# A change to a kernel

A Trainium2 kernel in raw Bass. Each change is traced through the code before it is run; then its result is given, and at the end why.

## The inputs

From the reference program:

~~~python
D_MODEL = 1024
BATCH = 1
SEQ = 256
DEPTH = 2
PLE_DIM = 256
N_EVEN = (DEPTH + 1) // 2
N_ODD = DEPTH // 2
DA_HEADS = 4
DA_HEAD_DIM = 64
DA_V_DIM = 2 * DA_HEAD_DIM
DA_QK_WIDTH = DA_HEADS * 2 * DA_HEAD_DIM
DA_WIDTH = DA_HEADS * DA_V_DIM
ROPE_THETA = 500000.0
ROT_DIM = DA_HEAD_DIM // 4
Q_BLOCK = 128
SC_WIDTH = 512
SC_WIDTH_CONV = 3
EVEN_IN_WIDTH = 3 * DA_QK_WIDTH // 2 * 2 // 2 * 0 + DA_QK_WIDTH * 2 + DA_WIDTH + 3 * SC_WIDTH
GM_WIDTH = D_MODEL
GM_GROUPS = 8
GM_GROUP_CH = GM_WIDTH // GM_GROUPS
GM_CHUNK = 128
D_FF = 2816
N_EXPERTS = 8
TOP_K = 2
MOE_BLOCK = 256
RMS_EPS = 1e-6
LN_EPS = 1e-5
HEAD_DIM = 64
D_MIX = D_MODEL
N_MIXERS = 4
N_GROUP_HEADS = D_MIX // (N_MIXERS * HEAD_DIM)
QB = 128
NEG = -1e30
TINY = 1e-30
BIG = 1e9
SWA_HEADS = N_GROUP_HEADS
SWA_KV_HEADS = 2
SWA_WINDOW = 128
MLA_HEADS = N_GROUP_HEADS
MLA_Q_RANK = 3 * D_MODEL // 16
MLA_KV_RANK = D_MODEL // 8
MLA_NOPE = 64
MLA_ROPE = 32
MLA_V = 64
ROPE_THETA_2 = 10000.0
NSA_CMP_LEN = 32
def setup_inputs(seed=0):
    out = dict(first_inputs(seed))
    for name, value in second_inputs(seed + 1).items():
        if name != "x":
            out[name + "_2"] = value
    return out
def setup_inputs(seed=0):
    import zlib
    import numpy as np
    out = dict(_drawn_inputs(seed))
    spreads = {}
    factors = {'ln_ple': 3.44,
     'c_ln_b': 4.944,
     'norm_mix_g_2': 8.0,
     'norm_mlp_g_2': 4.542,
     'b_ada_2': 2.674,
     'swa_sinks_2': 28.112,
     'mla_q_norm_g_2': 8.0,
     'mla_kv_norm_g_2': 8.0,
     'nsa_cmp_pos_k_2': 8.0,
     'nsa_cmp_pos_v_2': 31.15,
     'nsa_cmp_k_w1_2': 4.334,
     'nsa_cmp_k_w2_2': 4.198,
     'final_norm_g_2': 8.293}
    for name, (base, spread) in spreads.items():
        noise = np.random.default_rng([zlib.crc32(name.encode()), seed]).standard_normal(out[name].shape)
        drawn = base * np.exp(spread * noise) if base else spread * noise
        out[name] = jnp.asarray(drawn.astype(out[name].dtype))
    for name, factor in factors.items():
        out[name] = (out[name] * factor).astype(out[name].dtype)
    return out
~~~

## The kernel

This version passes the check below. Parts that the changes do not touch are left out, as marked.

~~~python
import math
from contextlib import ExitStack
import numpy as np
import concourse.bass as bass
from concourse import mybir
F32 = mybir.dt.float32
F32R = mybir.dt.float32r
I32 = mybir.dt.int32
U32 = mybir.dt.uint32
ALU = mybir.AluOpType
ACT = mybir.ActivationFunctionType
AX = mybir.AxisListType
P = 128
D = 1024
S = 256
KT = D // P
# ... lines 17 to 43 left out
TAIL = 8
# ... lines 45 to 61 left out
def stream_order():
# ... lines 63 to 65 left out
    for n in range(SLOTS):
        if n in hosts:
            host, first, put = hosts[n], n, 0
        if host is not None:
            l, count = host
            due = ADA_SLOTS * max(0, n - first - 2) // (count - 3)
            order += [("ada", ADA_SLOTS * l + a) for a in range(put, due)]
            put = due
            if n == first + count - 1:
# ... lines 75 to 90 left out
    held, before = {}, []
# ... lines 92 to 133 left out
def score_bank(block_layer, g, i):
    return 0 if block_layer is not None and i <= TAIL else 2 * (g % 2)
# ... lines 136 to 144 left out
def build(nc, a, out):
    stream, consts, pos, lam_in, ln_rows, w_s, sinks, bada_rows, fin_row, x_in = (
        a[n] for n in ("stream", "consts", "pos", "lam", "ln_rows", "w_s", "sinks", "bada_rows", "fin_row", "x"))
    with ExitStack() as ctx:
# ... lines 149 to 152 left out
        ps = ctx.enter_context(nc.psum_tensor("ps", [P, 8, BANK], F32))
# ... lines 154 to 156 left out
        x_hi = sb("x_hi", [P, KT, S], F32R)
        x_lo = sb("x_lo", [P, KT, S], F32R)
# ... lines 159 to 218 left out
        blk_hi, blk_lo = (v[:, 2:4, :].rearrange("p a s -> p (a s)").rearrange("p (v l n) -> p v l n", v=2, n=16)
                          for v in (x_hi, x_lo))
# ... lines 221 to 242 left out
        def bank(b, n=1):
# ... lines 244 to 301 left out
        ple_gated = sem("ple_gated")
# ... lines 303 to 313 left out
        class Pass:
            def __init__(self, name, chunk, landed, hi_ready, lo_ready, done, first_slot):
                self.chunk, self.landed, self.first = chunk, landed, first_slot
# ... lines 317 to 327 left out
                self.hidT_hi = sem(name + "hidT_hi")
                self.hidT_lo = sem(name + "hidT_lo")
                self.y_kept = sem(name + "y_kept")
                self.scattered = sem(name + "scattered")
                self.merged = sem(name + "merged")
        more_landed = [sem(f"more_landed{r}") for r in range(RING)]
        more_hi = sem("more_hi_ready")
        more_lo = sem("more_lo_ready")
        more_done = sem("more_done")
        csilu_ready = sem("csilu_ready")
        squares_ready = sem("squares_ready")
        latsum_ready = sem("latsum_ready")
        latms_ready = sem("latms_ready")
        latroot_ready = sem("latroot_ready")
        latent_ready = sem("latent_ready")
        mlaheads_kept = sem("mlaheads_kept")
        mlakeys_ready = sem("mlakeys_ready")
        kpe_taken = sem("kpe_taken")
        mlarot_ready = sem("mlarot_ready")
        mla_ready = sem("mla_ready")
        cmpblk_ready = sem("cmpblk_ready")
        cmpact_ready = sem("cmpact_ready")
        cmpT_ready = sem("cmpT_ready")
        cmp_ready = sem("cmp_ready")
        cmp_kept = sem("cmp_kept")
        gateT_ready = sem("gateT_ready")
        gates_ready = sem("gates_ready")
        dve_step = sem("dve_step")
        act_step = sem("act_step")
        pool_step = sem("pool_step")
        moe = Pass("moe_", 0, landed, hi_ready, lo_ready, half_done, W_MOE)
        second_pass = Pass("more_", 1, more_landed, more_hi, more_lo, more_done, 0)
        EH = 2 * 3 * J1
        BODY = 2 * EH
        assert BODY // 2 % RING == 0 and BODY % PAIRS == 0
        def merge_bank(e, t):
            return 0 if (e, t) == (NE - 1, 1) else 6
        def overflowing(eng):
            eng.wait_ge(routed, 1)
            return eng.value_load(most_i[0:1, 0:1], min_val=0, max_val=S) > P
        def bc(ap, n):
            return ap.unsqueeze(2).broadcast_to([ap.shape[0], ap.shape[1], n])
        def rep(ap, n):
            return ap.unsqueeze(1).broadcast_to([ap.shape[0], n, ap.shape[1]])
        block = ctx.enter_context(nc.Block())
        @block.sync
        def _(sp):
            sp.dma_start(resid[:, :, :], x_in.rearrange("(b p) n -> p b n", p=P)).then_inc(resid_in, 16)
            def refill(start, end):
                for q in range(start, end):
                    if q >= RING:
                        kind, n = ORDER[q - RING]
                        sp.wait_ge({"work": lo_ready, "ada": folded}[kind], 2 * (n + 1))
                    sp.dma_start(ring[:, q % RING, :], stream[q]).then_inc(landed[q % RING], 16)
            after_moe = PLACE["work", W_PLE1]
            refill(0, after_moe)
            with sp.If(overflowing(sp)):
                sp.wait_ge(lo_ready, 2 * W_PLE1)
                for i, n in enumerate(slots_by_expert()):
                    if i >= RING:
                        sp.wait_ge(more_lo, 2 * (i + 1 - RING))
                    sp.dma_start(ring[:, i % RING, :], stream[PLACE["work", n]]).then_inc(more_landed[i % RING], 16)
                sp.wait_ge(more_lo, 2 * len(slots_by_expert()))
            refill(after_moe, len(ORDER))
            for t in range(QB):
                sp.wait_ge(out_ready, t + 1)
                sp.dma_start(out[t * P:(t + 1) * P, :], rows[:, t, :]).then_inc(out_done, 16)
            sp.wait_ge(out_done, 16 * QB)
        @block.tensor
        def _(pe):
            def half_slot(m, shape):
                pe.wait_ge(lo_ready, m + 1)
                return [w.rearrange("p (k n) -> p k n", k=shape) for w in half_buffer(m)]
            def product(out_, lhs, rhs, start, stop):
                pe.matmul(out_, lhs[0], rhs[0], start=start, stop=False)
# ... lines 403 to 408 stand in the diff
                    c = slice(f * P, (f + 1) * P)
                    if k == 4:
                        return pe.transpose(at, rows[:, t, c], ident)
                    src = rows if k == 6 else resid
                    return pe.matmul(at, src[:, t, c], diag[:, t, :], start=True, stop=True)
                def scaled(t):
                    if k == 4:
# ... lines 416 to 421 stand in the diff
                scaled(1)
                for f in range(KT):
                    if f == 4:
                        for late in range(4, KT):
                            turn(0, late)
                    last = turn(1, f)
                    if f % 2:
                        last.then_inc(rowsT_ready, 1)
                if k != 4:
                    unsplit[0] = KT * NORM_AT[k]
            def x_tile(k):
                if unsplit[0] is not None:
                    pe.wait_ge(normed, unsplit[0] + k + 1)
                    if k == KT - 1:
                        unsplit[0] = None
            def feature_tile(m, b, i):
                w = half_slot(m, KT)
                for k in range(KT):
                    x_tile(k)
                    last = product(ps[:, b, i * S:(i + 1) * S], [v[:, k, :] for v in w],
                                   (x_hi[:, k, :], x_lo[:, k, :]), k == 0, k == KT - 1)
                last.then_inc(half_done, 1)
            def tiles(n0, count, job0, fresh, first=0):
                for s in range(first, count):
                    if s >= 4 or not fresh:
                        pe.wait_ge(projT_kept, job0 + s - 3)
                    for i in range(2):
                        feature_tile(2 * (n0 + s) + i, s % 4, i)
            row_end = [None]
            def row_tile(m, lhs, b0, start, stop):
                w = half_slot(m, 1)
                for t in range(QB):
                    row_part(w, t, lhs, b0, start, stop)
                    if t == 1:
                        row_end[0].then_inc(half_done, 1)
            def row_part(w, t, lhs, b0, start, stop):
                for h in range(2):
                    row_end[0] = product(ps[:, b0 + 2 * t + h, :], [v[:, t * P:(t + 1) * P] for v in lhs],
                                            [v[:, 0, h * BANK:(h + 1) * BANK] for v in w], start, stop)
            def last_rows(m, lhs, b0, start):
                w = [half_slot(m + n, 1) for n in range(len(lhs))]
                for t in range(QB):
                    for n in range(len(lhs)):
                        row_part(w[n], t, lhs[n], b0, start and n == 0, n == len(lhs) - 1)
                        if t == 1:
                            row_end[0].then_inc(half_done, 1)
                    if t == 0:
                        row_end[0].then_inc(first_rows, 1)
            def row_product(n0, b0, branch=False):
                whole = KT - 3 if branch else KT
                for k in range(whole):
                    x_tile(k)
                    row_tile(2 * n0 + k, (x_hi[:, k, :], x_lo[:, k, :]), b0, k == 0, k == KT - 1)
                if branch:
                    last_rows(2 * n0 + whole, [(x_hi[:, k, :], x_lo[:, k, :]) for k in range(whole, KT)], b0, False)
            def value_rows(n0):
                for k in range(KT):
                    if k % 2 == 0:
                        w = half_slot(2 * n0 + k // 2, 2)
                    for t in range(QB):
                        last = product(ps[:, 4 + t, :], [v[:, k, t * P:(t + 1) * P] for v in (x_hi, x_lo)],
                                       [v[:, k % 2, :] for v in w], k == 0, k == KT - 1)
                    if k % 2:
                        last.then_inc(half_done, 1)
            def cat_transpose(tiles_):
                for t in range(QB):
                    for half in range(tiles_ // 4):
                        for i in range(4):
                            f = 4 * half + i
                            last = pe.transpose(ps[:, 4 + 2 * t + half, i * P:(i + 1) * P],
                                                rows[:, t, f * P:(f + 1) * P], ident)
                        last.then_inc(catT_ready, 1)
            def attention_parts(layer):
                groups = attention_groups(layer)
                base = GROUP_BASE[0 if layer is None else layer + 1]
                def scores(i):
                    kind, qb, hg = groups[i]
                    g = base + i
                    b = score_bank(layer, g, i)
                    if layer is not None and 1 <= i <= TAIL:
                        pe.wait_ge(max_ready, g)
                    elif i >= 2:
                        pe.wait_ge(max_ready, g - 1)
                    kw = NCMP if kind == "nsac" else P * (qb + 1)
                    qs = slice(qb * P, (qb + 1) * P)
                    for u in range(4):
                        if kind == "diff":
                            r, h = 64 * (u // 2), 2 * hg + u % 2
                            q, k = zqk[r:r + 64, h, qs], zqk[r:r + 64, 4 + h, 0:kw]
                        elif kind == "swa":
                            r = 64 * (u // 2)
                            q, k = zT[r:r + 64, T_SWAQ + u % 2, qs], zT[r:r + 64, T_SWAK, 0:kw]
                        elif kind == "moba":
                            r = 64 * (u // 2)
                            q, k = zT[r:r + 64, T_MOBQ + u % 2, qs], zT[r:r + 64, T_MOBK + u % 2, 0:kw]
                        elif kind == "mla":
                            q, k = qm[:, u, qs], km[:, u, 0:kw]
                        else:
                            r = 64 * (u // 2)
                            q = zT[r:r + 64, T_NSAQ + u % 2, qs]
                            k = {"nsac": kcmp[r:r + 64, 0:NCMP], "nsas": zT[r:r + 64, T_KS, 0:kw],
                                 "nsaw": zT[r:r + 64, T_KW, 0:kw]}[kind]
                        last = pe.matmul(ps[:, b + u // 2, (u % 2) * S:(u % 2) * S + kw], q, k,
                                         start=True, stop=True)
                    last.then_inc(scores_ready, 1)
                def transposes(i):
                    kind, qb, hg = groups[i]
                    g = base + i
                    pe.wait_ge(exp_ready, g + 1)
                    pe.wait_ge(probT_kept, g)
                    nkb = 1 if kind == "nsac" else qb + 1
                    kp = NCMP if kind == "nsac" else P
                    for u in range(4):
                        for kb in range(nkb):
                            n = u * nkb + kb
                            last = pe.transpose(ps[0:kp, 4 + n // 4, (n % 4) * P:(n % 4 + 1) * P],
                                                score[:, g % 2, u, kb * P:kb * P + kp], ident)
                    last.then_inc(probT_ready, 1)
                def mix(i):
                    kind, qb, hg = groups[i]
                    g = base + i
                    pe.wait_ge(probT_kept, g + 1)
                    if layer is not None:
                        if i >= 1:
                            pe.wait_ge(mixed_kept, g)
                    elif i >= 2:
                        pe.wait_ge(mixed_kept, g - 1)
                    nkb = 1 if kind == "nsac" else qb + 1
                    kp = NCMP if kind == "nsac" else P
                    vw = P if kind == "diff" else 64
                    for u in range(4):
                        o = head_of(kind, u)
                        for kb in range(nkb):
                            if kind == "diff":
                                h = 2 * hg + u % 2
                                v = v1[:, kb, h * P:(h + 1) * P]
                            elif kind == "swa":
                                v = v2[:, kb, (o // 2) * 64:(o // 2) * 64 + 64]
                            elif kind == "nsas":
                                v = v2[:, kb, 128:192]
                            elif kind == "nsaw":
                                v = v2[:, kb, 192:256]
                            elif kind == "moba":
                                v = v2[:, kb, 256 + o * 64:256 + o * 64 + 64]
                            elif kind == "mla":
                                v = vm[:, kb, o * 64:o * 64 + 64]
                            else:
                                v = vcmp[0:kp, :]
                            last = pe.matmul(ps[:, mix_bank(layer, g), o * vw:(o + 1) * vw],
                                             probT[0:kp, g % 2, u * nkb + kb, :], v,
# ... lines 572 to 591 stand in the diff
                    pe.wait_ge(hid_ready, ready(j - 2))
                for s, b in enumerate(banks):
                    for i in range(2):
                        feature_tile(2 * (n + s) + i, b, i)
            def down(n, j, ready, first, final):
                pe.wait_ge(hid_ready, ready(j))
                lhs = [[v[:, j % 2, kk * S:(kk + 1) * S] for v in (h_hi, h_lo)] for kk in range(2)]
                if final:
                    last_rows(2 * n, lhs, 4, False)
                    return
                for kk in range(2):
                    row_tile(2 * n + kk, lhs[kk], 4, first and kk == 0, False)
            def swiglu(n0):
                n = n0
                def ready(j):
                    return j + 1
                for j in range(J1 + 1):
                    if j < J1:
                        up(n, [2 * (j % 2), 2 * (j % 2) + 1], j, ready)
                        n += 2
                    if j >= 1:
                        down(n, j - 1, ready, j == 1, j == J1)
                        n += 1
            def ada_columns(l, p0):
                for part in (p0, p0 + 1):
                    for f in range(KT):
                        c = KT * part + f
                        last = pe.matmul(ps[:, COLUMN_BANK[l][p0 // 2], c:c + 1], acc[:, part, f * P:(f + 1) * P], ones[:, 0:1],
                                         start=True, stop=True)
                last.then_inc(ada_summed, 1)
            def ada_gates(banks):
                for n in range(4):
                    pe.matmul(ps[:, banks[n], :], ones[:, :], acc[:, 4 + n // 2, n % 2 * BANK:(n % 2 + 1) * BANK],
                              start=True, stop=True).then_inc(gates_summed, 1)
            pe.wait_ge(consts_in, 16)
            pe.wait_ge(consts_made, 1)
            rowsT(0)
            tiles(W_QK, 4, 0, True)
            tiles(W_BCH, 1, 4, False)
            pe.wait_ge(projT_kept, 4)
            pe.wait_ge(tables_in, 16)
            for t in range(8):
                last = pe.matmul(ps[:, 4 + t // 2, (t % 2) * S:(t % 2 + 1) * S], col("rot0"), zqk[:, t, :],
                                 start=True, stop=True)
            last.then_inc(rot_ready, 1)
            tiles(W_BCH, 6, 4, False, 1)
            pe.wait_ge(roped, 1)
            value_rows(W_V)
            pe.wait_ge(projT_kept, 10)
            pe.wait_ge(vrows_kept, 1)
            parts = attention_parts(None)
            parts[0](0)
            parts[0](1)
            attention_rest(parts, 0, 4)
            pe.wait_ge(heads_ready, 1)
            cat_transpose(4)
            pe.wait_ge(catT_kept, 2)
            pe.wait_ge(conv_ready, 1)
            row_product(W_OUT0, 4, branch=True)
            rowsT(1)
            swiglu(W_FFN0)
            def ple(layer, n0):
                row_product(n0, 0)
                pe.wait_ge(ple_split, layer + 1)
                last_rows(2 * (n0 + 4), [[v[:, 0, k * S:(k + 1) * S] for v in (h_hi, h_lo)] for k in range(2)], 4, True)
            pe.wait_ge(folded, 2 * ADA_SLOTS)
            ada_gates((0, 1, 2, 3))
            rowsT(2)
            pe.wait_ge(gates_kept, 4)
            ple(0, W_PLE0)
            pe.wait_ge(ple_gated, 4)
            ada_columns(0, 0)
            ada_columns(0, 2)
            rowsT(3)
            pe.wait_ge(ada_taken, 2)
# ... lines 667 to 704 left out
            def moe_up(m, k0, s, c0):
                w = half_slot(m, 2)
                for i in range(2):
                    k = k0 + i
                    last = product(ps[:, s % 2, :], [v[:, k, c0:c0 + P] for v in (x_hi, x_lo)],
# ... lines 710 to 764 left out
                    moe_up(2 * (n + 1) + h, 4 + 2 * h, s, c0)
                if s >= 1:
                    moe_down(s - 1)
            def more_experts(w):
                gather(w, 1)
                with pe.Fori(0, NE // 2) as turn:
                    for x in range(2):
                        expert(w, turn, x)
            def expert(w, turn_, x):
                def e(per, plus):
                    return turn_ * (2 * per) + (x * per + plus)
                pe.wait_ge(w.gathered_lo, e(2, 2))
                def weights(i, k):
                    pe.wait_ge(w.lo_ready, turn_ * BODY + (2 * w.first + x * EH + i + 1))
                    return [v[:, (x * EH + i) % PAIRS, :].rearrange("p (k n) -> p k n", k=k) for v in (w_hi, w_lo)]
                def up(i, b, k0):
                    for h in range(2):
                        m = weights(2 * i + h, 2)
                        for k in range(2):
                            kk = k0 + 2 * h + k
                            last = product(ps[:, b, :], [v[:, kk, 0:P] for v in (x_hi, x_lo)],
                                           [v[:, k, :] for v in m], kk == 0, kk == KT - 1)
                        last.then_inc(w.done, 1)
                def turn(j):
                    pe.wait_ge(w.hid_ready, e(J1, j + 1))
                    for i in range(2):
                        c = 256 * (j % 2) + i * P
                        last = pe.transpose(ps[:, 2, c:c + P], hid_rows[:, j % 2, i * P:(i + 1) * P], ident)
                    last.then_inc(w.hidT_ready, 1)
                def down(i, j):
                    pe.wait_ge(w.hidT_lo, e(J1, j + 1))
                    for kk in range(2):
                        m = weights(2 * i + kk, 1)
                        for h in range(2):
                            last = product(ps[:, 4 + h, :], [v[:, j % 2, kk * P:(kk + 1) * P] for v in (h_hi, h_lo)],
                                           [v[:, 0, h * BANK:(h + 1) * BANK] for v in m],
                                           j == 0 and kk == 0, j == J1 - 1 and kk == 1)
                        last.then_inc(w.done, 1)
                n = 0
                for j in range(J1 + 1):
                    if j < J1:
                        up(n, j % 2, 0)
                    if j == 1:
                        pe.wait_ge(w.merged, e(1, 1))
                    if j >= 1:
                        turn(j - 1)
                    if j == 2:
                        for t in range(QB):
                            last = pe.transpose(ps[:, 3, t * P:(t + 1) * P], selg[:, t, :], ident)
                        last.then_inc(w.selT_ready, 1)
                    if j < J1:
                        up(n + 1, j % 2, 4)
                        n += 2
                    if j >= 1:
                        down(n, j - 1)
                        n += 1
                gather(w, e(1, 2))
                pe.wait_ge(w.selT_kept, e(1, 1))
                pe.wait_ge(w.y_kept, e(2, 2))
                for t in range(QB):
                    for h in range(2):
                        last = pe.matmul(ps[:, (4, 2)[t] + h, :], selT[:, t, :], y_rows[:, h * BANK:(h + 1) * BANK],
                                         start=True, stop=True)
                    last.then_inc(w.scattered, 1)
            gather(moe, 1)
            for s in range(STEPS):
                moe_step(s)
            moe_turn(STEPS - 1)
            moe_down(STEPS - 1)
            for t in range(QB):
                moe_scatter(NE - 1, t)
            with pe.If(overflowing(pe)):
                more_experts(second_pass)
            rowsT(5)
            ple(1, W_PLE1)
# ... lines 840 to 845 stand in the diff
                    ada_columns(1, 0)
                    rowsT(8)
                    pe.wait_ge(ada_taken, 3)
                job0 = 10 + IN_SLOTS * l
                def in_tile(t, halves=(0, 1)):
                    for i in halves:
                        if i == 0 and t >= 4:
                            pe.wait_ge(projT_kept, job0 + t - 1)
                        feature_tile(2 * (n0 + IN_AT[t]) + i, IN_BANK[t], i)
                in_tile(0)
                in_tile(1)
                if l == 1:
                    ada_columns(1, 2)
                    ada_gates((4, 5, 6, 7))
                in_tile(2)
                if l == 1:
                    pe.wait_ge(gates_kept, 8)
                value_rows(n0 + B_V)
                pe.wait_ge(squares_ready, l + 1)
                pe.matmul(ps[:, 6, 0:S], ones[:, :], scratch[:, 0:S], start=True, stop=True)
                for k, r in enumerate((P, 64)):
                    last = pe.matmul(ps[:, 6, S:2 * S], ones[0:r, :], scratch[0:r, (k + 1) * S:(k + 2) * S],
                                     start=k == 0, stop=k == 1)
                last.then_inc(latsum_ready, 1)
                for t in range(QB):
                    last = pe.transpose(ps[:, 7, t * P:(t + 1) * P], zT[:, T_REST, t * P:(t + 1) * P], ident)
                last.then_inc(gateT_ready, 1)
                if l == 1:
                    pe.wait_ge(ada_taken, 4)
                in_tile(3)
                uq = 2 * (n0 + B_SMALL)
                def mla_queries():
                    w = half_slot(uq, 2)
                    pe.wait_ge(projT_kept, job0 + IN_SLOTS)
                    pe.wait_ge(latent_ready, l + 1)
                    for h in range(4):
                        for k in range(2):
                            last = product(ps[:, 2 + h // 2, (h % 2) * S:(h % 2 + 1) * S],
                                           [v[:, k, h * P:(h + 1) * P] for v in w],
                                           [v[:, 1 + k, :] for v in (lat_hi, lat_lo)], k == 0, k == 1)
                    last.then_inc(half_done, 1)
                def mla_keys():
                    w = half_slot(uq + 1, 1)
                    pe.wait_ge(mlaheads_kept, 3 * l + 1)
                    for h in range(4):
                        last = product(ps[:, 2 + h // 2, (h % 2) * S:(h % 2 + 1) * S],
                                       [v[:, 0, h * P:(h + 1) * P] for v in w],
                                       [v[:, 0, :] for v in (lat_hi, lat_lo)], True, True)
                    last.then_inc(mlakeys_ready, 1)
                def mla_values():
                    w = half_slot(uq + 1, 1)
                    pe.wait_ge(mlaheads_kept, 3 * l + 2)
                    for t in range(QB):
                        last = product(ps[:, 2, t * S:(t + 1) * S],
                                       [v[:, 0, t * P:(t + 1) * P] for v in (lat_hi, lat_lo)],
                                       [v[:, 0, 512:768] for v in w], True, True)
                    last.then_inc(half_done, 1)
                    pe.matmul(ps[:, 3, 0:S], col("rotm"), zT[:, T_REST, :], start=True, stop=True)\
                        .then_inc(mlarot_ready, 1)
                def mla_rotations():
                    pe.wait_ge(mlaheads_kept, 3 * l + 3)
                    pe.wait_ge(kpe_taken, l + 1)
                    for h in range(4):
                        last = pe.matmul(ps[:, 2 + h // 2, (h % 2) * S:(h % 2 + 1) * S], col("rotm"), qm[:, h, :],
                                         start=True, stop=True)
                    last.then_inc(mlarot_ready, 1)
                def compress(which, h):
                    if (which, h) == (0, 0):
                        pe.wait_ge(cmpblk_ready, l + 1)
                        pe.wait_ge(gates_ready, l + 1)
                    w = half_slot(2 * (n0 + B_CMP + which) + h, 8)
                    for j in range(8):
                        last = product(ps[0:16, 7, which * P:(which + 1) * P],
                                       [v[:, which, 8 * h + j, :] for v in (blk_hi, blk_lo)],
                                       [v[:, j, :] for v in w], h == 0 and j == 0, h == 1 and j == 7)
                    last.then_inc(half_done, 1)
                def compressed_columns():
                    pe.wait_ge(cmpact_ready, 2 * l + 1)
                    for which in range(2):
                        last = pe.transpose(ps[:, 7, which * 16:which * 16 + NCMP], hidr[0:NCMP, which, :],
                                            ident[0:NCMP, 0:NCMP])
                    last.then_inc(cmpT_ready, 1)
                def compressed_heads():
                    pe.wait_ge(cmpact_ready, 2 * l + 2)
                    pe.matmul(ps[:, 7, 32:32 + NCMP], col("cmpw2", 192 * l, P), hidc[:, 0, 0:NCMP],
                              start=True, stop=True)
                    pe.matmul(ps[0:NCMP, 7, 64:128], hidc[:, 1, 0:NCMP], col("cmpw2", 192 * l + P, 64),
                              start=True, stop=True).then_inc(cmp_ready, 1)
                dense = [(lambda: in_tile(4, (0,)), lambda: in_tile(4, (1,))),
                         (lambda: in_tile(5, (0,)), lambda: in_tile(5, (1,))),
                         (lambda: in_tile(6, (0,)), lambda: in_tile(6, (1,))),
                         (mla_queries, mla_keys),
                         (mla_values, lambda: compress(0, 0)),
                         (lambda: compress(0, 1), lambda: compress(1, 0)),
                         (mla_rotations, lambda: compress(1, 1)),
                         (compressed_columns, compressed_heads)]
                parts = scores, transposes, mix = attention_parts(l)
                pe.wait_ge(projT_kept, job0 + 3)
                scores(0)
                pe.wait_ge(vrows_kept, 2 + l)
                for i, (first, second) in enumerate(dense):
                    first()
                    if i == 1:
                        pe.wait_ge(projT_kept, job0 + 5)
                    if i + 1 == TAIL:
                        pe.wait_ge(mla_ready, l + 1)
                    scores(i + 1)
                    transposes(i)
                    second()
                    mix(i)
                scores(TAIL + 1)
                pe.wait_ge(cmp_kept, l + 1)
                attention_rest(parts, TAIL, 12, 5)
                pe.wait_ge(mixed_kept, GROUP_BASE[1 + l] + 12)
                pe.wait_ge(heads_ready, 3 + l)
                cat_transpose(8)
                pe.wait_ge(catT_kept, 10 + 4 * l)
                row_product(n0 + B_OUT, 4, branch=True)
                rowsT(7 + 2 * l)
                step0 = J1 + l * J2
                def ready(j):
                    return step0 + j + 1
                n = n0 + B_MLP
                for j in range(J2 + 1):
                    if j < J2:
                        up(n, [j % 2], j, ready)
                        n += 1
                    if j >= 1:
                        down(n, j - 1, ready, j == 1, j == J2)
                        n += 1
        @block.vector
        def _(dve):
            steps = [0]
            def link(ins):
                steps[0] += 1
                ins.then_inc(dve_step, 1)
                dve.wait_ge(dve_step, steps[0])
            split_at, split_end = [0], [2 * W_PLE1]
            def fold(slot):
                l, q = slot // ADA_SLOTS, PLACE["ada", slot]
                dve.wait_ge(landed[q % RING], 16 * (q // RING + 1))
                for h in range(2):
                    i = 2 * (slot % ADA_SLOTS) + h
                    k, part = i // 6, i % 6
                    src = ring[:, q % RING, h * HALF:(h + 1) * HALF]
                    c = csilu[:, k:k + 1]
                    if k == 0 and part < 4:
                        ins = dve.tensor_scalar(acc[:, part, :], src, c, None, ALU.mult)
                    else:
                        if k == 0:
                            dve.wait_ge(bada_in, 16 * (l + 1))
                        else:
                            dve.wait_ge(folded, 2 * ADA_SLOTS * l + i - 5)
                        ins = dve.scalar_tensor_tensor(out=acc[:, part, :], in0=src, scalar=c, in1=acc[:, part, :],
                                                       op0=ALU.mult, op1=ALU.add)
                    ins.then_inc(folded, 1)
            def split_to(m_end):
                for m in range(split_at[0], min(m_end, split_end[0])):
                    if m % 2 == 0:
                        for slot in ada_before(m // 2):
                            fold(slot)
                    dve.wait_ge(hi_ready, m + 1)
                    a = m % 2 * HALF
                    hi, lo = half_buffer(m)
                    q = PLACE["work", m // 2]
                    dve.tensor_tensor(lo, ring[:, q % RING, a:a + HALF], hi.bitcast(F32), ALU.subtract)\
                        .then_inc(lo_ready, 1)
                    split_at[0] = m + 1
            def slots_done(n):
                split_to(reach(2 * n))
                dve.wait_ge(half_done, 2 * n)
            def split(hi, lo, src):
                link(dve.tensor_copy(hi, src))
                return dve.tensor_tensor(lo, src, hi.bitcast(F32), ALU.subtract)
            roots = [0]
            def root(src, n, scale, eps):
                dve.tensor_scalar(stat[:, 0:n], src, scale, eps, ALU.mult, ALU.add).then_inc(root_asked, 1)
                roots[0] += 1
                dve.wait_ge(root_ready, roots[0])
            norms = [0]
            def sum_of_squares(k, n):
                dve.wait_ge(squared, sum(SQUARES[:k]) + n)
            def ask_root(k, t):
                if k == 6:
                    sum_of_squares(6, 2 * t + 2)
                    m, q = stat[:, 2 * t:2 * t + 1], stat[:, 2 * t + 1:2 * t + 2]
                    dve.tensor_scalar(m, stat[:, 8 + 2 * t:9 + 2 * t], 1.0 / D, RMS_EPS, ALU.mult, ALU.add)
                    link(dve.tensor_scalar(q, stat[:, 9 + 2 * t:10 + 2 * t], 1.0 / D, None, ALU.mult))
                    ins = dve.scalar_tensor_tensor(out=q, in0=m, scalar=RMS_EPS, in1=q, op0=ALU.mult, op1=ALU.add)
                elif t == 0:
                    if SQUARES[k] == 2:
# ... lines 1037 to 1063 left out
            def norm(k, gain, shift=None, next_half=None, before=None, between=None):
# ... lines 1065 to 1086 left out
                for f in range(KT):
# ... lines 1088 to 1090 left out
                    hi = x_hi[:, f, :].bitcast(F32)
                    if shift is not None:
# ... lines 1093 to 1096 left out
                        ins = dve.tensor_tensor(x_lo[:, f, :], xT[:, f, :], hi, ALU.subtract)
                    else:
                        ins = dve.scalar_tensor_tensor(out=x_lo[:, f, :], in0=ps[:, 4 + f // 2, (f % 2) * S:(f % 2 + 1) * S],
# ... lines 1100 to 1129 left out
            def attention_parts(layer):
                groups = attention_groups(layer)
                base = GROUP_BASE[0 if layer is None else layer + 1]
                def soften(i):
# ... lines 1134 to 1145 left out
                    else:
                        table = {"swa": col("window", qb * S, kw), "nsac": col("nsac", qb * NCMP, NCMP)}
                        first = {"swa": 0, "moba": 2}.get(kind, 1)
                        for u in range(4):
                            ins = dve.scalar_tensor_tensor(
                                out=sc[:, u, :], in0=table.get(kind, col("alibi", qb * S, kw)),
                                scalar=SLOPES[first + 3 * head_of(kind, u)] * 8.0, in1=src[:, u, :], op0=ALU.mult, op1=ALU.add)
# ... lines 1153 to 1200 left out
            def attention_rest(parts, first, count):
                soften, finish = parts
                for i in range(first, count):
                    if i + 2 < count:
                        soften(i + 2)
                    if i > first:
                        finish(i - 1)
                finish(count - 1)
# ... lines 1209 to 1225 left out
            def keep_cat(count, before, gain=None):
                for n in range(count):
                    dve.wait_ge(catT_hi, before + n + 1)
                    t, h = (n, 0) if count == 2 else (n // 2, n % 2)
                    at = slice(None), slice(4 * h, 4 * h + 4), slice(t * P, (t + 1) * P)
                    src = ps[:, 4 + 2 * t + h, :].rearrange("p (f s) -> p f s", f=4)
                    hi = x_hi[at].bitcast(F32)
                    if gain is None:
                        ins = dve.tensor_tensor(x_lo[at], src, hi, ALU.subtract)
                    else:
                        ins = dve.scalar_tensor_tensor(out=x_lo[at], in0=src, scalar=gain, in1=hi,
# ... lines 1237 to 1312 left out
            def keep_conv():
                split(x_hi[:, 4:8, :], x_lo[:, 4:8, :], zh).then_inc(conv_ready, 1)
            parts = attention_parts(None)
            parts[0](0)
            parts[0](1)
            keep_conv()
            attention_rest(parts, 0, 4)
# ... lines 1320 to 1341 left out
            def ple(layer, k, last=None):
# ... lines 1343 to 1345 left out
                for t in range(QB):
# ... lines 1347 to 1350 left out
                    for half in range(2):
                        c = slice(half * BANK, (half + 1) * BANK)
                        dve.wait_ge(ple_gated, 4 * layer + 2 * t + half + 1)
# ... lines 1354 to 1443 left out
            def take(w, counts, c0=0):
# ... lines 1445 to 1449 left out
                for h in range(2):
                    dve.wait_ge(w.gathered_hi, counts[h])
                    f = slice(4 * h, 4 * h + 4)
                    dve.tensor_tensor(x_lo[:, f, c0:c0 + P], xT[:, f, 0:P], x_hi[:, f, c0:c0 + P].bitcast(F32),
# ... lines 1454 to 1495 left out
            def expert(w, turn, x, at):
                def e(per, plus):
                    return turn * (2 * per) + (x * per + plus)
                def ahead(halves):
                    for m in range(at[0], min(x * EH + halves + PAIRS, BODY)):
                        dve.wait_ge(w.hi_ready, turn * BODY + (2 * w.first + m + 1))
# ... lines 1502 to 1555 left out
            for l in range(2):
# ... lines 1557 to 1624 left out
                parts = soften, finish = attention_parts(l)
                split_to(reach(h0 + 12))
                soften(0)
                for i in range(TAIL):
# ... lines 1629 to 1635 left out
                finish(TAIL - 1)
                soften(TAIL + 1)
                attention_rest(parts, TAIL, 12)
# ... lines 1639 to 1651 left out
        def _(act):
# ... lines 1653 to 1693 left out
            def norm_hi(k, splits=None, between=None):
# ... lines 1695 to 1707 left out
                for f in range(KT):
                    if k < 6:
                        ins = act.activation(x_hi[:, f, :], tile_(f), ACT.Copy, scale=col("gain", 8 * k + f, 1))
                    else:
# ... lines 1712 to 1717 left out
                        ins = act.activation(x_hi[:, f, :], xT[:, f, :], ACT.Copy)
# ... lines 1719 to 1727 left out
            def keep_tiles(dst, count, n0, first=0):
                for s in range(first, count):
# ... lines 1730 to 1770 left out
            def attention_rest(parts, first, count):
                exps, keep = parts
                for i in range(first, count):
                    keep(i)
                    if i + 2 < count:
                        exps(i + 2)
            def keep_cat(count, before, gain=None):
                for n in range(count):
                    act.wait_ge(catT_ready, before + n + 1)
                    t, half = (n, 0) if count == 2 else (n // 2, n % 2)
                    act.activation(x_hi[:, 4 * half:4 * half + 4, t * P:(t + 1) * P],
# ... lines 1782 to 1798 left out
            parts = attention_parts(None)
            parts[0](0)
            parts[0](1)
            attention_rest(parts, 0, 4)
# ... lines 1803 to 1809 left out
            def ple(layer):
                slots_done((W_PLE0, W_PLE1)[layer] + 4)
                for b in range(4):
                    act.activation(rows[:, b // 2, (b % 2) * BANK:(b % 2 + 1) * BANK], ps[:, b, :], ACT.Sigmoid)\
                        .then_inc(ple_gated, 1)
# ... lines 1815 to 1839 left out
            def take(w, counts, c0=0):
                for h in range(2):
                    act.wait_ge(w.gathered, counts[h])
                    f = slice(4 * h, 4 * h + 4)
                    act.activation(x_hi[:, f, c0:c0 + P], xT[:, f, 0:P], ACT.Copy).then_inc(w.gathered_hi, 1)
# ... lines 1845 to 1873 left out
            def expert(w, turn, x, at):
                def e(per, plus):
                    return turn * (2 * per) + (x * per + plus)
                def ahead(halves):
                    for m in range(at[0], min(x * EH + halves + PAIRS, BODY)):
                        n, a = m // 2, m % 2 * HALF
                        act.wait_ge(w.landed[n % RING],
                                    turn * (16 * (BODY // 2 // RING)) + 16 * (w.first // RING + n // RING + 1))
                        if m >= PAIRS:
                            act.wait_ge(w.done, turn * BODY + (2 * w.first + m + 1 - PAIRS))
# ... lines 1884 to 1886 left out
                def done(halves):
                    ahead(halves)
                    act.wait_ge(w.done, turn * BODY + (2 * w.first + x * EH + halves))
# ... lines 1890 to 1924 left out
            for l in range(2):
# ... lines 1926 to 1968 left out
                parts = exps, keep = attention_parts(l)
                exps(0)
                for i in range(TAIL):
# ... lines 1972 to 1979 left out
                exps(TAIL + 1)
                attention_rest(parts, TAIL, 12)
# ... lines 1982 to 1994 left out
        def _(pool):
# ... lines 1996 to 2043 left out
        both = np.concatenate([w[:, 256 * j:256 * (j + 1)] for w in (w1, w3)], 1)
# ... lines 2045 to 2201 left out
~~~

## The check

Each version is built for the chip and then run in the instruction-level simulator with its race detector on. The run must end, and the outputs must be finite and agree with the reference within bounds. A version can fail by a data race, a semaphore race, a deadlock, NaN or inf, wrong values, a read of memory that it has not written, or a refusal by the build. The simulator fills memory that was never written with NaN and refuses most reads of bytes that still belong to an earlier tile.

## Change 1, to the kernel above

~~~diff
--- before.py
+++ after.py
@@ -403,6 +403,10 @@
                 pe.matmul(out_, lhs[0], rhs[1], start=False, stop=False)
                 return pe.matmul(out_, lhs[1], rhs[0], start=False, stop=stop)
             unsplit = [None]
+            def keep_warm(n, b):
+                for _ in range(n):
+                    pe.matmul(ps[:, b, :], x_hi[:, 6, 0:P], x_lo[:, 4:6, :].rearrange("p a s -> p (a s)"),
+                              start=True, stop=True)
             def rowsT(k):
                 def turn(t, f):
                     at = ps[:, 4 + f // 2, (f % 2) * S + t * P:(f % 2) * S + (t + 1) * P]
@@ -416,6 +420,8 @@
                         pe.wait_ge(rows_scaled, t + 1)
                     else:
                         pe.wait_ge(diag_ready, 2 * NORM_AT[k] + t + 1)
+                if k in (1, 6, 7, 9):
+                    keep_warm(18, 2)
                 scaled(0)
                 for f in range(4):
                     turn(0, f)
@@ -572,20 +578,16 @@
                                              start=kb == 0, stop=kb == nkb - 1)
                     last.then_inc(mixed_ready, 1)
                 return scores, transposes, mix
-            def keep_warm(n):
-                for _ in range(n):
-                    pe.matmul(ps[:, 7, :], x_hi[:, 6, 0:P], x_lo[:, 4:6, :].rearrange("p a s -> p (a s)"),
-                              start=True, stop=True)
             def attention_rest(parts, first, count, warm=0):
                 scores, transposes, mix = parts
                 for i in range(first, count):
                     if i + 2 < count:
                         scores(i + 2)
-                    keep_warm(warm)
+                    keep_warm(warm, 7)
                     transposes(i)
                     if i > first:
                         mix(i - 1)
-                    keep_warm(warm)
+                    keep_warm(warm, 7)
                 mix(count - 1)
             def up(n, banks, j, ready):
                 if j >= 2:
@@ -840,6 +842,7 @@
             for l in range(2):
                 n0 = W_BLK + l * B_ALL
                 if l == 0:
+                    pe.wait_ge(ple_gated, 8)
                     rowsT(6)
                 else:
                     pe.wait_ge(folded, 4 * ADA_SLOTS)
~~~

### Trace

1. Hunks in order.
 - Hunk 1: `keep_warm(n, b)` is now defined before `rowsT`. It writes `ps[:, b, :]` and reads `x_hi[:, 6, 0:P]` and `x_lo[:, 4:6, :]`.
 - Hunk 2: for k in (1, 6, 7, 9), `keep_warm(18, 2)` runs before `scaled(0)`, so 18 writes go to bank 2.
 - Hunk 3: the old definition goes; `attention_rest` passes bank 7.
 - Hunk 4: `pe.wait_ge(ple_gated, 8)` before `rowsT(6)`.

2. Hunk 1, legality. The stationary slice is 128 columns, the moving one 2*256 = 512, and the output `ps[:, 2, :]` is 512 fp32, one bank. The operand pair is unchanged and both are F32R in SBUF. The Trainium skill limits a matmul output to one 2 KiB bank, and this fills exactly one. Legal.

3. Hunk 3. The two calls `keep_warm(warm, 7)` issue the same matmuls as before, with warm 0 or 5. The definition precedes both users in the same function. Lines 667-704 and 710-764 are left out, so whether an old one-argument call stands there is not visible.

4. `start=True` clears written-bits over bank 2. Is an accumulation open there? Before k=1, 7 and 9 comes `row_product(..., 4, branch=True)`, in banks 4-7 and ended by `last_rows`. Before k=6 comes `ple(1, W_PLE1)`, whose bank 0-3 group stops at k == KT-1. The transposes that follow write banks 4-7. No group is open in bank 2.

5. k=1: who may still read bank 2? First-layer scores use `2 * (g % 2)`, so g=1 and g=3 occupy banks 2-3. The old guard `pe.wait_ge(max_ready, g - 1)` frees the same bank for g+2, so scores are finished with once max_ready has counted them. For g=3, `transposes(3)` waits `exp_ready` 4, and exponentials need that maximum. Tile readers of banks 0-3 were closed by `projT_kept` 10. `mix_bank` is left out, but `heads_ready` 1 and `catT_kept` 2 are waited on before the row product. Nothing printed remains on bank 2.

6. k=7 and k=9. For i <= TAIL = 8 scores sit in bank 0; i = 9..11 alternate by parity. The last reuse is drained through `exp_ready` for each group, then `pe.wait_ge(mixed_kept, GROUP_BASE[1 + l] + 12)` covers all twelve mixes, whichever bank holds them. The latent-head products in banks 2-3 were taken before `pe.wait_ge(mla_ready, l + 1)`. For l=1 the gate sums in 4-7 were closed by `gates_kept` 8, and `ada_columns(1, 2)` by `ada_taken` 4. Bank 2 is quiet.

7. k=6: a collision with ScalarE? `ple` puts its gate product in banks 0-3, and ScalarE runs `act.activation(rows..., ps[:, b, :], ACT.Sigmoid).then_inc(ple_gated, 1)` for b = 0..3. TensorE could otherwise arrive while b=2 is being read, and the skill's PSUM page makes a write against a read in one bank an error. Layer 0 brings the count to 4 and layer 1 to 8. The new wait of 8 needs all four layer-1 sigmoids. The increment sits on the reading instruction, so it marks completion. VectorE's following work waits `ple_gated` and the printed part does not show it reading bank 2.

8. Can that wait hang? The sigmoids wait on `slots_done(W_PLE1 + 4)`, whose `half_done` comes from `row_product`, issued earlier on TensorE. The remaining PE work in `ple` is also earlier. Nothing in `rowsT(6)` feeds those sigmoids. Only ScalarE increments the semaphore, and 8 is its full total, so neither cycle nor ambiguity.

9. Operands: could somebody write `x_hi[:, 6]` or `x_lo[:, 4:6]` during the 18 matmuls? `norm_hi` rewrites x_hi from transposed tiles, which need `rowsT_ready`. That increment is on transposes issued after keep_warm, and the skill states MATMULs start and complete in program order. x_lo follows x_hi. `keep_cat` and `keep_conv` are earlier: `catT_kept` and `conv_ready` are waited on. `take` writes belong to the experts, before `rowsT(5)`. `blk_hi`/`blk_lo` cover k 2:4 only.

10. Could a squares scratch alias those tiles? For k=1, 7, 9, `last_rows` reads k = 5..7 for t=1 after `first_rows` has released t=0, so x is live there anyway. For k=6 the aliasing lines are left out. All bytes were written earlier by norms, so no NaN source appears.

11. After keep_warm the next writers of bank 2 are TensorE, such as `up` with `[2, 3]` at j=1, or `in_tile` products with start at k == 0. They overwrite, and their readers wait on later increments. No stale value is consumed.

12. Forecast: no fault found. The riskiest new access is the bank 2 write at k=6 against the sigmoid of b=2, closed by `pe.wait_ge(ple_gated, 8)`. The residue is unseen aliasing and unseen readers of bank 2. A pass is expected.

Verdict before the run: it passes the check (chance of passing: 88 in 100).

### Result

The version passed the check. It also gave the right result on a Trainium2 chip.

## Why change 1 passed

A near version failed with a data race:

~~~text
PsumBankConflict: PSUM bank conflict (core 0): PE WRITE(ps) and the earlier Activation READ(ps) both use PSUM bank 2, partitions 0-31, and nothing orders them: the earlier instruction is Activation instruction #1027 and engine PE is only synchronized with Activation instructions through #1023.
Prior Instruction I-23422 : ACT Activation out=[dt.float32@rows_set+1024:[[2048, 128], [1, 512]]] in=[dt.float32@ps_set+1024:[[4096, 128], [1, 512]], 0, 1, 0] func=ActivationFunctionType.Sigmoid  update:S[ple_gated]++1
[cut]
~~~

From that version to this one:

~~~diff
--- before.py
+++ after.py
@@ -404,7 +404,7 @@
                 return pe.matmul(out_, lhs[1], rhs[0], start=False, stop=stop)
             unsplit = [None]
-            def keep_warm(n):
+            def keep_warm(n, b):
                 for _ in range(n):
-                    pe.matmul(ps[:, 2, :], x_hi[:, 6, 0:P], x_lo[:, 4:6, :].rearrange("p a s -> p (a s)"),
+                    pe.matmul(ps[:, b, :], x_hi[:, 6, 0:P], x_lo[:, 4:6, :].rearrange("p a s -> p (a s)"),
                               start=True, stop=True)
             def rowsT(k):
@@ -422,5 +422,5 @@
                         pe.wait_ge(diag_ready, 2 * NORM_AT[k] + t + 1)
                 if k in (1, 6, 7, 9):
-                    keep_warm(18)
+                    keep_warm(18, 2)
                 scaled(0)
                 for f in range(4):
@@ -579,12 +579,14 @@
                     last.then_inc(mixed_ready, 1)
                 return scores, transposes, mix
-            def attention_rest(parts, first, count):
+            def attention_rest(parts, first, count, warm=0):
                 scores, transposes, mix = parts
                 for i in range(first, count):
                     if i + 2 < count:
                         scores(i + 2)
+                    keep_warm(warm, 7)
                     transposes(i)
                     if i > first:
                         mix(i - 1)
+                    keep_warm(warm, 7)
                 mix(count - 1)
             def up(n, banks, j, ready):
@@ -841,4 +843,5 @@
                 n0 = W_BLK + l * B_ALL
                 if l == 0:
+                    pe.wait_ge(ple_gated, 8)
                     rowsT(6)
                 else:
@@ -956,5 +959,5 @@
                 scores(TAIL + 1)
                 pe.wait_ge(cmp_kept, l + 1)
-                attention_rest(parts, TAIL, 12)
+                attention_rest(parts, TAIL, 12, 5)
                 pe.wait_ge(mixed_kept, GROUP_BASE[1 + l] + 12)
                 pe.wait_ge(heads_ready, 3 + l)
~~~

The riskiest place is `rowsT(6)`. `keep_warm(18, 2)` sits ahead of `scaled(0)`, so in that function nothing waits before the 18 writes to bank 2. Just earlier, `ple(1, W_PLE1)` leaves its gate product in banks 0 to 3, and ScalarE reads each bank with `ACT.Sigmoid` and `.then_inc(ple_gated, 1)`.

`pe.wait_ge(ple_gated, 8)` holds TensorE until four sigmoids of each layer have completed.

The near version lacks that line. Its message names an Activation read of `ps_set+1024`, which is bank 2 at 512 words a bank, writing `rows_set+1024`: the sigmoid of b = 2, t = 1. PE was synchronized only through #1023, the read being #1027. The part of the message shown gives no PE id. The printed lines leave one writer, the `keep_warm` at k = 6: after layer 0 `pe.wait_ge(ple_gated, 4)` already stands, and after layer 1's gate product that call makes the first write of bank 2.

In the kernel before the change, `rowsT(6)` wrote only banks 4 to 7, and the next tile products wait on `normed`, likely after the gated work (those lines are left out).

The rule is in the message and also on the PSUM skill page: a TensorE write and a ScalarE read of one bank and quadrant must be ordered. The page makes an actual overlap a hardware error; no run of the near version on a chip is shown.

The trace in hindsight. The forecast was right, and step 7 decided it: it named the b = 2 sigmoid, the read that the near run reports, and the wait of 8 that orders it.

Steps 4 and 9 use a loose word: "The transposes that follow" and "That increment is on transposes". For k = 1, 6, 7 and 9 `turn` returns `pe.matmul` against `diag`; only k = 4 calls `pe.transpose`. The order argument survives, since these are TensorE matmuls too.

Step 6's "scores sit in bank 0" is false: `ps[:, b + u // 2, ...]` puts them in banks 0 and 1, which still leaves bank 2 alone. Step 5 slips by two in the guard: `pe.wait_ge(max_ready, g - 1)` frees the bank of group g - 2 for group g. Step 10's reads of k = 5..7 do not cover tile 4 of `x_lo`, which `keep_warm` also reads.

Step 8's "Only ScalarE increments the semaphore" rests partly on left-out lines; the printed ones agree. Steps 5, 6, 10 and 11 also lean on left-out readers, `mix_bank`, `IN_BANK` or aliasing. The pass settles those doubts for the simulator, and the correct result on the chip agrees.

To carry over. When filler matmuls are placed ahead of a function's first wait, find the last reader of their PSUM bank on the other engines at every call, and check that TensorE is synchronized with that engine's instructions through that read.
